# A change to a kernel

A Trainium2 kernel in raw Bass. Each change is traced through the code before it is run; then its result is given, and at the end why.

## The inputs

From the reference program:

~~~python
D_MODEL = 1024
BATCH = 1
SEQ = 512
DEPTH = 1
SSD_HEADDIM = 64
SSD_HEADS = 24
SSD_INNER = SSD_HEADS * SSD_HEADDIM
SSD_GROUPS = 4
SSD_STATE = 128
SSD_CONV = 5
SSD_CHUNK = 128
SSD_BC = 2 * SSD_GROUPS * SSD_STATE
XBC_DIM = SSD_INNER + SSD_BC
S5_GROUP = 16
S5_WIDTH = 768
S5_GROUPS = S5_WIDTH // S5_GROUP
S5_STATE = 64
N_BRANCHES = 2
IN_COLS = SSD_INNER + XBC_DIM + 2 * SSD_HEADS + S5_WIDTH + N_BRANCHES * D_MODEL
SPLITS = (SSD_INNER, SSD_INNER + XBC_DIM, SSD_INNER + XBC_DIM + 2 * SSD_HEADS,
          SSD_INNER + XBC_DIM + 2 * SSD_HEADS + S5_WIDTH)
N_EXPERTS = 16
EXPERT_FF = 2816
CAPACITY_FACTOR = 2
DEEPNORM_ALPHA = (2.0 * DEPTH) ** 0.25
DEEPNORM_BETA = (8.0 * DEPTH) ** -0.25
LN_EPS = 1e-5
RMS_EPS = 1e-5
F32 = jnp.float32
kernel_name = "hybrid_ssd_s5_ec_moe_deepnorm"
~~~

The reference program's inputs, by name, type and shape:

~~~text
x: float32 [1, 512, 1024]
w_in: float32 [1, 1024, 6960]
conv_w: float32 [1, 5, 2560]
conv_b: float32 [1, 2560]
ssd_a_log_f: float32 [1, 24]
ssd_a_log_b: float32 [1, 24]
ssd_dt_bias_f: float32 [1, 24]
ssd_dt_bias_b: float32 [1, 24]
ssd_d: float32 [1, 24]
ssd_norm_g: float32 [1, 1536]
w_out_ssd: float32 [1, 1536, 1024]
s5_a_re_f: float32 [1, 48, 64]
s5_a_im_f: float32 [1, 48, 64]
s5_log_step_f: float32 [1, 48]
s5_a_re_b: float32 [1, 48, 64]
s5_a_im_b: float32 [1, 48, 64]
s5_log_step_b: float32 [1, 48]
s5_b_re: float32 [1, 48, 64, 16]
s5_b_im: float32 [1, 48, 64, 16]
s5_c_re: float32 [1, 48, 16, 64]
s5_c_im: float32 [1, 48, 16, 64]
s5_d: float32 [1, 768]
w_glu_a: float32 [1, 768, 1024]
w_glu_b: float32 [1, 768, 1024]
w_o: float32 [1, 1024, 1024]
ln1_g: float32 [1, 1024]
ln1_b: float32 [1, 1024]
w_router: float32 [1, 1024, 16]
w_e1: float32 [1, 16, 1024, 2816]
w_e3: float32 [1, 16, 1024, 2816]
w_e2: float32 [1, 16, 2816, 1024]
ln2_g: float32 [1, 1024]
ln2_b: float32 [1, 1024]
~~~

## The kernel

This version passes the check below. Parts that the changes do not touch are left out, as marked.

~~~python
from contextlib import ExitStack
import numpy as np
import concourse.bass as bass
from concourse import mybir
F32 = mybir.dt.float32
ALU = mybir.AluOpType
ACT = mybir.ActivationFunctionType
AX = mybir.AxisListType
P = 128
D_MODEL, SEQ = 1024, 512
KT = D_MODEL // P
TT = SEQ // P
HEADS, HEADDIM, GROUPS = 24, 64, 4
HG = HEADS // GROUPS
GI = HG * HEADDIM
INNER = HEADS * HEADDIM
XBC = INNER + 2 * GROUPS * P
CONV = 5
S5_W, S5_K, S5_P = 768, 16, 64
S5_G = S5_W // S5_K
# ... lines 21 to 27 stand in the diff
COL_Z, COL_XBC = 0, INNER
COL_DT = COL_XBC + XBC
COL_U = COL_DT + 2 * HEADS
COL_GA = COL_U + S5_W
COL_GB = COL_GA + D_MODEL
EXPERTS, FF = 16, 2816
CAP = 2 * SEQ // EXPERTS
PAIRS = EXPERTS // 2
BANKS = [(512 * i, min(512, FF - 512 * i)) for i in range(6)]
# ... lines 37 to 40 left out
ALPHA = 2.0 ** 0.25
# ... lines 42 to 48 left out
class Space:
    def __init__(self, arena, at, end):
        self.arena, self.at, self.end = arena, at, end
    def take(self, *shape, parts=P):
        n = int(np.prod(shape))
        v = self.arena[0:parts, self.at:self.at + n]
        self.at += n
        assert self.at <= self.end, (self.at, self.end)
        if len(shape) > 1:
            names = "abcdef"[:len(shape)]
            v = v.rearrange(f"p ({' '.join(names)}) -> p {' '.join(names)}", **dict(zip(names, shape)))
        return v
class Steps:
    def __init__(self, eng, sem):
        self.eng, self.sem, self.n = eng, sem, 0
    def done(self, ins):
        ins.then_inc(self.sem, 1)
        self.n += 1
        return ins
    def wait(self):
        self.eng.wait_ge(self.sem, self.n)
    def link(self, ins):
        self.done(ins)
        self.wait()
def last(ap, n):
    s = list(ap.shape)
    return ap.unsqueeze(len(s)).to_broadcast(s + [n])
def mid2(ap, n):
    return ap.unsqueeze(2).to_broadcast([ap.shape[0], ap.shape[1], n, ap.shape[2]])
def first(ap, n):
    return ap.unsqueeze(1).to_broadcast([ap.shape[0], n, ap.shape[1]])
def weight_slices():
# ... lines 81 to 83 left out
    s += [("w_in", 0, KT, COL_XBC + 512 * i, 512) for i in range(XBC // 512)]
    s += [("w_in", 0, KT, COL_Z + GI * g, GI) for g in range(GROUPS)]
    for n in range(2):
        s += [("glu_b", 0, 6, 512 * n, 512), ("glu_a", 0, 6, 512 * n, 512),
              ("w_out", 0, 6, 512 * n, 512), ("w_out", 6, 6, 512 * n, 512)]
    s += [("w_o", 0, KT, 0, 512), ("w_o", 0, KT, 512, 512)]
# ... lines 90 to 98 stand in the diff
        at += n
        behind.append(max([v for v in range(u) if places[v] < at and places[v] + sizes[v] > places[u]], default=None))
    return places, behind
def encoder(nc, A, out):
    SL = weight_slices()
    GROUPS_E = expert_groups()
    group_at = {g: i for i, g in enumerate(GROUPS_E)}
    unit_size = [2 * FF if g[0] < 2 else BANKS[g[2]][1] // P * D_MODEL for g in GROUPS_E for e in range(2)]
# ... lines 107 to 113 left out
    NW = 2
# ... lines 115 to 119 left out
    toep_dram = nc.dram_tensor("toeplitz_scratch", (S5_W, (2 * T - 1) * S5_K), F32, kind="Internal").ap()
    with ExitStack() as ctx:
        WORDS = 57040
        arena = ctx.enter_context(nc.sbuf_tensor("arena", [P, WORDS], F32))
# ... lines 124 to 137 stand in the diff
        W0 = WORDS - NW * KT * 512
# ... lines 139 to 150 stand in the diff
        vbd = x_nat.rearrange("p a b -> p (a b)").rearrange("p (n g d r c) -> p n g d r c", n=2, g=QB, d=2, r=2)
        U = S.take(GP, NC)
        M = S.take(GP, P)
        vc = S.take(2, QB, 2, 2, (T + 1) * S5_K)
        wc = S.take(QB, 2, 2, T * S5_K)
# ... lines 156 to 164 left out
        eye2, d_diag, d_col = S.take(S5_K, parts=32), S.take(GP, S5_K, parts=32), S.take(GP, parts=32)
# ... lines 166 to 168 left out
        fine, coarse = S.take(2, 2 * GP, FINE), S.take(2, 2 * GP, NC // FINE)
        cos_t, sin_t = S.take(2, QB, NC), S.take(2, QB, NC)
        zr, zi, t1, t2, sr, si = (S.take(QB, NC) for _ in range(6))
        E = Space(arena, S.at, s5_end)
# ... lines 173 to 179 stand in the diff
        gstage = S.take(512)
        ang, ang_half = y5[:, 0:LEVELS * 2 * GP], gstage[:, 0:LEVELS * 2 * GP]
        Z_AHEAD = 2
        S = Space(arena, R.at, top)
        xs = S.take(TT, INNER)
# ... lines 185 to 197 left out
        S = Space(arena, S.at, top)
        dmat, uf, emat, gmat = S.take(HG, P), S.take(HG, P), S.take(HG, P), S.take(2, HG, P)
        S = Space(arena, S2.at - 4 * SEQ, top)
        rhs_f, rhs_b = S.take(HG, P), S.take(HG, P)
        S = Space(arena, late_at, top)
        small_at = S.at
# ... lines 204 to 212 stand in the diff
        sg = S.take(2, 2, TT, 512)
# ... lines 214 to 234 stand in the diff
        sin_done v_ready w_ready rot_angle rot_sin rot_ready gate_ps gate_copied g_stored sg_loaded bd_ready
        toep_ps toep_built toep_stored toep_loaded wT_ps wT_copied F_ps F_read par_ready conv_tap sel_built
        tab_ready X_ready y5_ps y5_copied y5_stored yT5_loaded ysT_ready slice_used dve_step act_step
        pool_step m_cleared maps_cleared xbc_ps xbc_raw conv_done silu_done nat_ps nat_copied z_ps z_silu
# ... lines 239 to 245 stand in the diff
        x_loaded = [sem(f"x_loaded_{i}") for i in range(TT)]
        slice_loaded = [sem(f"slice_loaded_{i}") for i in range(NW)]
# ... lines 248 to 251 left out
        for g in GROUPS_E:
            which, p, j = g
# ... lines 254 to 262 left out
        def _(sp):
# ... lines 264 to 278 left out
            def slices(i0, i1):
                for i in range(i0, i1):
# ... lines 281 to 283 left out
                    src = w_rows[name].rearrange("(k p) n -> p k n", p=P)[:, k0:k0 + nk, c0:c0 + w]
                    sp.dma_start(wring[:, i % NW, 0:nk, 0:w], src).then_inc(slice_loaded[i % NW], 16)
            def toeplitz_blocks(q):
                sp.wait_ge(s.toep_built, q + 1)
                sp.dma_start(toep_dram.rearrange("(g j) w -> j g w", j=2 * S5_K)[:, QB * q:QB * q + QB, :],
                             toep.rearrange("p g i k -> p g (i k)")).then_inc(s.toep_stored, 16)
                sp.wait_ge(s.toep_stored, 16 * (q + 1))
                for b in range(2):
                    for t in range(T):
                        r0 = b * T * S5_K + t * S5_K
                        src = toep_dram.rearrange("(g b j) w -> b j g w", b=2, j=S5_K)[
                            b, :, QB * q:QB * q + QB, (T - 1 - t) * S5_K:(2 * T - 1 - t) * S5_K]
                        sp.dma_start(M[r0:r0 + S5_K, QB * q:QB * q + QB, b * T * S5_K:(b + 1) * T * S5_K], src).then_inc(s.toep_loaded, 16)
            def y_to_dram(q):
                sp.wait_ge(s.y5_copied, q + 1)
                for b in range(2):
                    for t in range(T):
                        r0 = b * T * S5_K + t * S5_K
# ... lines 302 to 307 stand in the diff
                    r0 = b * T * S5_K + t * S5_K
                    sp.dma_start(U[r0:r0 + S5_K], u_dram.rearrange("(g b j) s c -> b s j g c", b=2, j=S5_K)[b, t]).then_inc(s.u_loaded, 16)
            slices(FIRST_GATE + 1, FIRST_GATE + 2)
            sp.wait_ge(s.m_cleared, 1)
# ... lines 312 to 321 left out
            sp.wait_ge(s.gate_ready, (GROUPS - 1) * TT)
            sp.wait_ge(s.y5_stored, 16 * 2 * T * NQ)
            sp.dma_start(ty5, y_dram.rearrange("(n p) t c -> p n (t c)", p=P)).then_inc(s.yT5_loaded, 16)
            slices(FIRST_MIX + 1, FIRST_MIX + 2)
            sp.wait_ge(s.yt_copied, 3 * GROUPS * TT)
            sp.wait_ge(s.g_stored, 16 * GATES)
            for half in range(2):
                for j in range(2):
                    sp.dma_start(sg[:, half, j], g_dram[2 * half + j]).then_inc(s.sg_loaded, 16)
            slices(FIRST_MIX + 2, len(SL))
            sp.wait_ge(s.mix_ps, 1)
# ... lines 333 to 339 stand in the diff
                which, p, j = GROUPS_E[u // 2]
# ... lines 341 to 349 stand in the diff
                sp.dma_start(arena[:, unit_place[u]:unit_place[u] + n_], src).then_inc(unit_loaded[u % LANDINGS], 16)
            for c in range(TT):
                sp.wait_ge(*((s.ln2_ready, c + 1) if c < TT - 1 else (s.ln2_last, 1)))
                sp.dma_start(out[0][P * c:P * c + P], acc[:, c, :]).then_inc(s.out_stored, 16)
            sp.wait_ge(s.out_stored, 16 * TT)
# ... lines 355 to 376 left out
        def _(pool):
# ... lines 378 to 380 left out
            for m, step, op in ((ident, 1, ALU.is_equal), (m_le, 1, ALU.is_ge), (m_gt, -1, ALU.is_gt), (m_ge, -1, ALU.is_ge), (m_lt, 1, ALU.is_gt)):
                pool.affine_select(out=m, in_=ones, pattern=[[step, P]], compare_op=op, fill=0.0, base=0,
                                   channel_multiplier=-step).then_inc(s.consts_ready, 1)
            pool.iota(chunk_no, pattern=[[1, NC]], base=0, channel_multiplier=0,
                      allow_small_or_imprecise_dtypes=True).then_inc(s.consts_ready, 1)
# ... lines 386 to 390 left out
            def rotated(out, x, y, ready=None):
# ... lines 392 to 405 left out
                else:
                    ins.then_inc(ready, 1)
                    n.wait()
# ... lines 409 to 418 left out
            def tables(q, d):
                gs = slice(GP * d + QB * q, GP * d + QB * q + QB)
                if q >= 1:
                    pool.wait_ge(s.X_ready, 2 * (q - 1) + d + 1)
# ... lines 423 to 428 stand in the diff
            for q in range(NQ):
                for d in range(2):
# ... lines 431 to 436 left out
            for i in range(GROUPS * TT):
# ... lines 438 to 443 left out
                pool.tensor_tensor(rhs_b, first(m_ge, HG), last(da[:, c, b], P), ALU.mult).then_inc(s.mats_ready, 1)
                if i == 0:
                    pool.wait_ge(s.silu_done, 20)
                if i >= 1:
                    pool.wait_ge(s.g_ready, i)
# ... lines 449 to 457 stand in the diff
                pool.tensor_tensor(acc[:, c, :], acc[:, c, :], lnrow[:, 1, :], ALU.add).then_inc(s.ln2_ready, 1)
        @block.scalar
        def _(act):
            n = Steps(act, s.act_step)
            def f(out, in_, func, **kw):
                return act.activation(out, in_, func, **kw)
            for d, side in enumerate("fb"):
                act.dma_start(par_raw[:, 3 * d, :], A["s5_a_re_" + side][0].rearrange("(g b) p -> g (b p)", b=2)).then_inc(s.params_loaded, 16)
                act.dma_start(par_raw[:, 3 * d + 1, :], A["s5_a_im_" + side][0].rearrange("(g b) p -> g (b p)", b=2)).then_inc(s.params_loaded, 16)
                act.dma_start(ls_raw[:, d, :], A["s5_log_step_" + side][0].rearrange("(g b) -> g b", b=2)).then_inc(s.params_loaded, 16)
            for r, name in enumerate(("s5_c_re", "s5_c_im")):
                for q in range(GP // 8):
                    for b in range(2):
                        act.dma_start(c_nat[:, q, r, b * S5_P:(b + 1) * S5_P],
# ... lines 472 to 478 stand in the diff
                act.dma_start(dt_bias[:, c], A["ssd_dt_bias_" + side][0].partition_broadcast(P)).then_inc(s.broadcasts_loaded, 16)
                act.dma_start(a_neg[:, c], A["ssd_a_log_" + side][0].partition_broadcast(P)).then_inc(s.broadcasts_loaded, 16)
            act.dma_start(d_row, A["ssd_d"][0].partition_broadcast(P)).then_inc(s.broadcasts_loaded, 16)
            for r, name in enumerate(("s5_b_re", "s5_b_im")):
                act.dma_start(b_raw[:, r], A[name][0].rearrange("(g b) p k -> (b p) g k", b=2)).then_inc(s.b_loaded, 16)
            act.wait_ge(s.par_ready, 1)
            f(small[:, 0], par[:, :, 2, :], ACT.Exp).then_inc(s.step_exp, 1)
            act.wait_ge(s.lr_ready, 1)
            f(small[:, 3], small[:, 1], ACT.Tanh, scale=0.5).then_inc(s.tanh_done, 1)
            act.wait_ge(s.theta_ready, 1)
            f(small[:, 5], small[:, 4], ACT.Sin)
            f(small[:, 6], small[:, 4], ACT.Sin, scale=0.5).then_inc(s.sin_done, 1)
            for c in range(S5_W // P):
                act.wait_ge(s.u_ps, c + 1)
                f(uT[:, c, :].rearrange("p (s c) -> p c s", s=T), ps[:, c % 2, :].rearrange("p (c s) -> p c s", s=T),
                  ACT.Copy).then_inc(s.u_copied, 1)
# ... lines 495 to 530 left out
                act.dma_start(g_dram[t // TT, :, t % TT, :], gstage).then_inc(s.g_stored, 16)
            act.wait_ge(s.maps_cleared, 3)
# ... lines 533 to 538 stand in the diff
            f(e_cs[:, :, 0:H], seg[:, 0], ACT.Exp)
            f(e_cs[:, :, H:2 * H], seg[:, 1], ACT.Exp)
            f(w_end[:, :, 0:H], seg[:, 2], ACT.Exp)
            f(w_end[:, :, H:2 * H], seg[:, 3], ACT.Exp)
            f(e_all, ps[:, 6, 0:8 * H].rearrange("p (c h) -> p c h", c=TT), ACT.Exp).then_inc(s.seg_exp, 1)
# ... lines 544 to 562 left out
            for b in range(XBC // 512 + 1):
# ... lines 564 to 570 left out
                for j in range(4):
                    i = 4 * (b - 1) + j
                    if 0 <= i < 16:
                        act.wait_ge(s.nat_ps, i + 1)
                        src = ps[:, 2 + i % 2, :].rearrange("p (c w) -> p c w", c=TT)
# ... lines 576 to 598 left out
            def y_copied(i):
                g, c = divmod(i, TT)
                act.wait_ge(s.yt_ps, i + 1)
                for j in range(3):
                    f(yT[:, 3 * g + j, P * c:P * c + P], ps[:, 1, P * j:P * (j + 1)], ACT.Copy,
                      scale=norm_g[:, 3 * g + j:3 * g + j + 1]).then_inc(s.yt_copied, 1)
# ... lines 605 to 608 left out
            for i in range(GROUPS * TT):
# ... lines 610 to 618 left out
                elif c == TT - 2:
                    act.wait_ge(s.yT5_loaded, 16)
                    for k in range(S5_W // P):
                        f(ysT[:, k, :].rearrange("p (c s) -> p c s", s=T), ty5[:, k, :].rearrange("p (s c) -> p c s", s=T),
                          ACT.Copy).then_inc(s.ysT_ready, 1)
# ... lines 624 to 632 left out
            def mix_transposed(c):
                for j in range(2):
                    act.wait_ge(s.mixT_ps, 2 * c + j + 1)
                    if c >= 2:
                        act.wait_ge(s.wo_ps, 2 * (c - 1))
                    f(mixT[:, c % 2, 4 * j:4 * j + 4, :].rearrange("p a b -> p (a b)"), ps[:, 2 * j, :], ACT.Copy).then_inc(s.mixT_copied, 1)
# ... lines 639 to 672 stand in the diff
                    f(hid[:, c0:c0 + w], ps[:, i, 0:w], ACT.Silu).then_inc(s.silu_half, 1)
            def hidden_columns(p, banks):
                for i in banks:
                    c0, w = BANKS[i]
                    act.wait_ge(s.hidT_ps, 6 * p + i + 1)
                    f(hid[:, c0:c0 + w], ps[:, i, 0:w], ACT.Copy).then_inc(s.hidT_copied, 1)
            def expert_rows(p):
                for j in range(2 if p + 1 < PAIRS else 1):
                    act.wait_ge(s.y_ps, 2 * p + j + 1)
# ... lines 682 to 691 stand in the diff
                    token_columns(p + 1)
                expert_rows(p)
            for c in range(TT):
                act.wait_ge(s.ln2_var, c + 1)
                f(mv[:, c, 2:3], mv[:, c, 1:2], ACT.Sqrt, bias=eps_col).then_inc(s.ln2_std, 1)
                if c < TT - 1:
                    act.wait_ge(s.ln2_rows, 2 * c + 2)
                    act.wait_ge(s.ln2_scale, c + 1)
                    f(acc[:, c, :], acc[:, c, :], ACT.Copy, scale=mv[:, c, 3:4]).then_inc(s.ln2_scaled, 1)
        @block.tensor
        def _(pe):
            def mm(out, lhsT, rhs, a, z):
                return pe.matmul(out, lhsT, rhs, start=a, stop=z)
# ... lines 705 to 724 left out
            def parameters_transposed():
                pe.wait_ge(s.params_loaded, 16 * PARAMS)
                pe.wait_ge(s.ls_filled, 1)
                for r in range(2):
                    for q in range(GP // 8):
                        pe.transpose(ps[:, 2 + r, P * q:P * q + P], c_nat[:, q, r, :], ident)
# ... lines 731 to 738 stand in the diff
                    w, i0 = slice_wait(), i
                if i == 1:
# ... lines 741 to 752 left out
            def gate(t, bank):
# ... lines 754 to 756 left out
                for k in range(KT):
                    r = mm(ps[:, bank, :], xT[:, k, P * c:P * c + P], gate_w[0][:, k, :], k == 0, k == KT - 1)
                r.then_inc(s.gate_ps, 1)
# ... lines 760 to 765 stand in the diff
                mm(ps[:, 5, 96 * i:96 * i + 96].rearrange("p (c h) -> p c h", c=TT), m, da[:, :, c0:c0 + H], True, True)
            mm(ps[:, 6, 0:8 * H].rearrange("p (c h) -> p c h", c=TT), ones, da, True, True).then_inc(s.seg_ps, 1)
            def toeplitz(q):
# ... lines 769 to 772 left out
                for d in range(2):
                    i0 = 0 if d == 0 else S5_K
                    for g in range(QB):
                        at = (d * QB + g) * 64
# ... lines 777 to 827 left out
            for b in range(XBC // 512 + 1):
# ... lines 829 to 839 left out
                for j in range(4):
                    i = 4 * (b - 1) + j
                    if 0 <= i < 16:
# ... lines 843 to 845 left out
                        src = xc[:, j, :] if i < 12 else bT[:, i - 12, :]
# ... lines 847 to 951 left out
            def mix_transposed(c):
# ... lines 953 to 955 left out
                else:
                    pe.wait_ge(s.mixT_copied, 2 * c)
                for j in range(2):
                    for k in range(4):
# ... lines 960 to 966 stand in the diff
                if c >= 2:
                    pe.wait_ge(s.wo_read, 2 * (c - 1))
                for j in range(2):
                    if c == 0:
# ... lines 971 to 1005 stand in the diff
                for e in range(2):
                    u = 2 * group_at[g] + e
# ... lines 1008 to 1027 stand in the diff
                            if k == 0 and which:
                                pe.wait_ge(s.silu_half, 6 * p + i + 1)
                            for e in range(2):
                                at = FF * (k % 2) + c0
                                r = mm(ps[64 * e:64 * e + 64, i, 0:n_], xin[:, k, 64 * e:64 * e + 64], w[e][:, at:at + n_], k == 0, k == KT - 1)
                            if k == KT - 1:
                                r.then_inc(s.up_ps, 1)
# ... lines 1035 to 1059 left out
            def scatter(p):
                for k in range(2 * TT):
# ... lines 1062 to 1066 left out
                    mm(ps[:, 6 + k % 2, :], selgT[:, c, :], ye[:, 512 * j:512 * j + 512], True, True).then_inc(s.sc_ps, 1)
            def gates_transposed(p):
                pe.wait_ge(s.sel_ready, p + 1)
                pe.wait_ge(s.hidT_copied, 6 * p + 3)
                for k in range(TT):
                    r = pe.transpose(ps[:, 2, P * k:P * k + P], selg[:, k].rearrange("p a b -> p (a b)"), ident)
                r.then_inc(s.selT_ps, 1)
# ... lines 1074 to 1082 stand in the diff
                up(p, 1)
                turn(p)
                if p:
# ... lines 1086 to 1090 left out
                else:
                    pe.wait_ge(s.hidT_copied, 6 * PAIRS)
# ... lines 1093 to 1103 left out
        def _(dve):
            n = Steps(dve, s.dve_step)
            tt, ts, stt = dve.tensor_tensor, dve.tensor_scalar, dve.scalar_tensor_tensor
# ... lines 1107 to 1125 left out
            def maps(q):
# ... lines 1127 to 1133 left out
                for d in range(2):
# ... lines 1135 to 1146 left out
                    else:
                        ins.then_inc(s.v_ready, 1)
                        n.wait()
# ... lines 1150 to 1155 left out
            dve.wait_ge(s.params_loaded, 16 * PARAMS)
            for d in range(2):
                r = dve.tensor_copy(par_raw[:, 3 * d + 2, :].rearrange("g (b p) -> g b p", b=2), last(ls_raw[:, d, :], S5_P))
            r.then_inc(s.ls_filled, 1)
            dve.wait_ge(s.vec_ps, 1)
            for r in range(2):
                n.done(dve.tensor_copy(c_map[:, r].rearrange("p g k -> p (g k)"), ps[:, 2 + r, 0:GP * S5_K]))
# ... lines 1163 to 1169 stand in the diff
            n.wait()
            n.done(tt(d_diag, first(eye2, GP), last(d_col, S5_K), ALU.mult))
            a_re, a_im = par[:, :, 0, :], par[:, :, 1, :]
# ... lines 1173 to 1355 left out
            for i in range(GROUPS * TT):
# ... lines 1357 to 1378 left out
                dve.tensor_tensor_reduce(out=y0, in0=ty[:, 3], in1=ty[:, 3], scale=1.0, scalar=0.0, op0=ALU.mult, op1=ALU.add,
                                         accum_out=rms[:, i % 2, 0:1]).then_inc(s.gate_ready, 1)
# ... lines 1381 to 1389 left out
            for hf in range(2):
# ... lines 1391 to 1398 left out
                for c in range(TT):
# ... lines 1400 to 1406 left out
                    tt(o, o, tmix, ALU.add).then_inc(s.mix_ready, 1)
            def moments(x, c, ready):
                for j in range(2):
                    n.done(dve.bn_stats(stats[:, j, :], x[:, 512 * j:512 * j + 512]))
                n.wait()
                dve.bn_aggr(mv[:, c, 0:2], stats).then_inc(ready, 1)
            def centred(x, out, c):
# ... lines 1414 to 1451 stand in the diff
                    dve.wait_ge(s.xin_ps, 2 * p)
                    dve.wait_ge(s.selT_ps, p)
                tt(sel, numbers, last(slotv[:, :, 2 * p:2 * p + 2], CAP), ALU.is_equal).then_inc(s.sel_built, 1)
                dve.wait_ge(s.sel_built, p + 1)
                tt(selg, sel, last(aff[:, :, 2 * p:2 * p + 2], CAP), ALU.mult).then_inc(s.sel_ready, 1)
            def hidden(p):
                for i, (c0, w) in enumerate(BANKS):
                    dve.wait_ge(s.silu_half, 6 * p + i + 1)
                    dve.wait_ge(s.up_ps, 12 * p + 6 + i + 1)
# ... lines 1461 to 1511 left out
~~~

## The check

Each version is built for the chip and then run in the instruction-level simulator with its race detector on. The run must end, and the outputs must be finite and agree with the reference within bounds. A version can fail by a data race, a semaphore race, a deadlock, NaN or inf, wrong values, a read of memory that it has not written, or a refusal by the build. The simulator fills memory that was never written with NaN and refuses most reads of bytes that still belong to an earlier tile.

## Change 1, to the kernel above

~~~diff
--- before.py
+++ after.py
@@ -21,7 +21,7 @@
 GP = S5_G // 2
 T = 4
 NC = SEQ // T
-PARAMS = 22
+PARAMS = 24
 QB = 4
 NQ = GP // QB
 FINE = 16
@@ -90,9 +90,13 @@
     return s
 def expert_groups():
     return [g for p in range(PAIRS) for g in [(w, p, j) for w in range(2) for j in range(ROW_BLOCKS)] + [(2, p, j) for j in range(BLOCKS)]]
-def ring_places(sizes, start, end):
+def ring_places(sizes, start, end, aside):
     at, places, behind = start, [], []
     for u, n in enumerate(sizes):
+        if u in aside:
+            places.append(aside[u])
+            behind.append(None)
+            continue
         if at + n > end:
             at = start
         places.append(at)
@@ -124,14 +128,14 @@
         ps = ctx.enter_context(nc.psum_tensor("ps", [P, 8, 512], F32))
         def sem(name):
             return ctx.enter_context(nc.semaphore(name))
-        C = Space(arena, 0, 2300)
+        C = Space(arena, 0, 2316)
         ident, eps_col = C.take(P), C.take(1)
         late_at = C.at
         m_le, m_gt, m_ge, m_lt, ones = (C.take(P) for _ in range(5))
         chunk_no = C.take(NC)
         conv_w, conv_b = C.take(XBC // P, CONV), C.take(XBC // P)
         dt_bias, a_neg = C.take(2 * HEADS), C.take(2 * HEADS)
-        d_row, norm_g = C.take(HEADS), C.take(INNER // P)
+        d_row, norm_g, ln1_cols = C.take(HEADS), C.take(INNER // P), C.take(2, KT)
         dtime = C.take(TT, 2 * HEADS)
         da, w_end, e_cs, e_all = (C.take(TT, 2 * HEADS) for _ in range(4))
         C0 = C.at
@@ -139,12 +143,13 @@
         wring = Space(arena, W0, WORDS).take(NW, KT, 512)
         R = Space(arena, C0, W0)
         xT = R.take(KT, SEQ)
-        top = W0 - KT * EXPERTS - S5_W // P * SEQ - INNER // P * SEQ
+        router_words = 2 * KT * EXPERTS + 2 * EXPERTS
+        top = W0 - router_words - S5_W // P * SEQ - INNER // P * SEQ
         H = Space(arena, top, W0)
         yT = H.take(INNER // P, SEQ)
         s5_end = H.at
         ysT = H.take(S5_W // P, SEQ)
-        w_r = H.take(KT, EXPERTS)
+        w_r, logit_rows = H.take(2, KT, EXPERTS), H.take(2, EXPERTS)
         uT = ysT
         S = Space(arena, R.at, s5_end)
         x_nat = S.take(TT, D_MODEL)
@@ -173,7 +178,7 @@
         b_raw, c_nat = E.take(2, GP, S5_K), E.take(GP // 8, 2, P)
         par_raw = E.take(6, P, parts=GP)
         ls_raw = E.take(2, 2, parts=GP)
-        vec_a, vec_b, vec_d = E.take(P, parts=120), E.take(P, parts=INNER // P), E.take(2 * S5_K, parts=GP)
+        vec_a, vec_b, vec_d = E.take(P, parts=120), E.take(P, parts=INNER // P + 2 * KT), E.take(2 * S5_K, parts=GP)
         rot_flat = [rot[:, r].rearrange("p l d g -> p (l d g)") for r in range(2)]
         X = S.take(2, 2, 2, QB, NC)
         y5 = S.take(QB * NC)
@@ -204,9 +209,10 @@
         mix = S.take(TT, D_MODEL)
         mixT = S.take(2, KT, P)
         mix_end = S.at
+        aside_at = S.at
         x_res = S.take(TT, D_MODEL)
+        lnrow = S.take(2, D_MODEL)
         h = S.take(TT, D_MODEL)
-        lnrow = S.take(2, D_MODEL)
         stats, mv = S.take(2, 6), S.take(TT, 4)
         hT = S.take(KT, P)
         ring_at = S.at
@@ -214,21 +220,27 @@
         sg_u = S.take(TT, 512)
         tmix = S.take(512)
         m_bank = ((0, 2, 3, 4), (1, 5, 6, 7))
+        def x_bank(c, j):
+            return 0 if c == TT - 1 and j else 1
         o_bank = ((3, 4), (6, 7))
         acc = x_res
-        unit_place, unit_behind = ring_places(unit_size, ring_at, WORDS)
+        ASIDE = 7
+        unit_place, unit_behind = ring_places(unit_size, ring_at, WORDS, {ASIDE: aside_at})
         S = Space(arena, small_at, mix_end)
         slot_no = S.take(CAP)
-        logit, ex_t = S.take(TT, EXPERTS), S.take(TT, EXPERTS)
-        sm = S.take(4, TT)
-        top8 = S.take(CAP // 8, 8, parts=EXPERTS)
         aff, slotv = S.take(TT, EXPERTS), S.take(TT, EXPERTS)
+        S3 = Space(arena, S.at, small_at + D_MODEL)
+        logit, ex_t = S3.take(TT, EXPERTS), S3.take(TT, EXPERTS)
+        sm = S3.take(3, TT)
+        top64 = S3.take(2, CAP, parts=EXPERTS)
+        threshold = S3.take(1, parts=EXPERTS)
+        work = S3.take(2 * P, parts=EXPERTS)
+        ones_l, m_le_l = S3.take(P), S3.take(P)
+        over = Space(arena, S3.at, mix_end).take(TT, 2, EXPERTS)
+        hid = S.take(FF)
         sel, selg = S.take(TT, 2, CAP), S.take(TT, 2, CAP)
         selgT = S.take(TT, P)
         xin = S.take(KT, P)
-        S3 = Space(arena, S.at, mix_end)
-        affT, work, cum = (S3.take(SEQ, parts=EXPERTS) for _ in range(3))
-        hid = S.take(FF)
         ye = hT.rearrange("p a b -> p (a b)")
         names = """b_loaded params_loaded broadcasts_loaded consts_ready xT_ps xT_copied vec_ps u_ps u_copied u_stored u_loaded
         dt_ps dt_abs dt_exp dt_ln da_ready seg_ps seg_exp ls_filled step_exp lr_ready tanh_done theta_ready
@@ -239,7 +251,8 @@
         xw_ready st_ps carried cb_ps segm_ps segm_exp mats_ready g_ready yd_ps y_read gate_ready rms_sqrt
         yn_ready yt_ps yt_copied mix_ps mix_sig mix_read glu_done mix_ready mixT_ps mixT_copied wo_ps wo_read
         var_ready std_ready h_ready xres_loaded ln_loaded hT_ps hT_copied wr_loaded logit_ps max_ready
-        rexp_done aff_ready affT_ps affT_copied slotT_ready slot_ps slots_ready sel_ready xin_ps xin_copied
+        rexp_done aff_ready affT_ps late_consts threshold_ready threshold_ps over_ready slot_ps wr_scaled rows_ps
+        sel_ready xin_ps xin_copied
         selT_ps selT_copied up_ps silu_half hid_ready hidT_ps hidT_copied y_ps ye_copied sc_ps acc_added group_used ln2_var
         ln2_std ln2_rows ln2_scale ln2_scaled ln2_ready ln2_last out_stored""".split()
         sems = {n: sem(n) for n in names}
@@ -302,6 +315,7 @@
                         dst = y_dram.rearrange("(g b k) t c -> b t k g c", b=2, k=S5_K)[b, t, :, QB * q:QB * q + QB, :]
                         sp.dma_start(dst, y5[r0:r0 + S5_K].rearrange("p (g c) -> p g c", g=QB)).then_inc(s.y5_stored, 16)
             slices(0, FIRST_GATE + 1)
+            sp.dma_start(w_r[:, 0], A["w_router"][0].rearrange("(k p) e -> p k e", p=P)).then_inc(s.wr_loaded, 16)
             sp.wait_ge(s.u_stored, 16 * (S5_W // P))
             for b in range(2):
                 for t in range(T):
@@ -333,7 +347,6 @@
             sp.dma_start(x_res, A["x"][0].rearrange("(t p) d -> p t d", p=P)).then_inc(s.xres_loaded, 16)
             for i, name in enumerate(("ln1_g", "ln1_b")):
                 sp.dma_start(lnrow[:, i, :], A[name][0].partition_broadcast(P)).then_inc(s.ln_loaded, 16)
-            sp.dma_start(w_r, A["w_router"][0].rearrange("(k p) e -> p k e", p=P)).then_inc(s.wr_loaded, 16)
             w_e = [A["w_e1"][0], A["w_e3"][0], A["w_e2"][0]]
             sp.wait_ge(s.mix_ready, 2 * TT)
             for u, n_ in enumerate(unit_size):
@@ -341,9 +354,11 @@
                 w = w_e[which][2 * p + u % 2]
                 rows = (256 * j, 2) if which < 2 else (BANKS[j][0], BANKS[j][1] // P)
                 src = w[rows[0]:rows[0] + P * rows[1]].rearrange("(p k) d -> p (k d)", k=rows[1])
-                if unit_place[u] + n_ > W0 - KT * EXPERTS and unit_behind[u] is None:
+                if u == ASIDE:
+                    sp.wait_ge(s.h_ready, TT)
+                elif unit_place[u] + n_ > W0 - router_words and unit_behind[u] is None:
                     sp.wait_ge(s.wo_ps, 2 * TT)
-                    sp.wait_ge(s.logit_ps, TT)
+                    sp.wait_ge(s.max_ready, TT)
                 freed = [v for v in (unit_behind[u], u - LANDINGS) if v is not None and v >= 0]
                 if freed:
                     sp.wait_ge(*group_released[GROUPS_E[max(freed) // 2]])
@@ -423,6 +438,10 @@
                 rotated([x[:, d].rearrange("p g (j i) -> p g j i", i=FINE) for x in (cos_t, sin_t)],
                         [mid2(fine[:, r, gs, :], NC // FINE) for r in range(2)],
                         [last(coarse[:, r, gs, :], FINE) for r in range(2)], s.tab_ready)
+            pool.wait_ge(s.par_ready, 1)
+            pool.wait_ge(s.wr_loaded, 16)
+            n.link(pool.tensor_tensor(w_r[:, 1], w_r[:, 0], last(ln1_cols[:, 1], EXPERTS), ALU.mult))
+            pool.tensor_tensor(w_r[:, 0], w_r[:, 0], last(ln1_cols[:, 0], EXPERTS), ALU.mult).then_inc(s.wr_scaled, 1)
             pool.wait_ge(s.rot_ready, 1)
             powers(fine, 0)
             powers(coarse, FINE.bit_length() - 1)
@@ -449,9 +468,12 @@
                 pool.tensor_tensor(uf, first(m_le, HG), last(dtime[:, c, f], P), ALU.mult)
                 n.link(pool.tensor_tensor(dmat, first(m_ge, HG), last(dtime[:, c, b], P), ALU.mult))
                 pool.tensor_tensor(dmat, dmat, uf, ALU.add).then_inc(s.mats_ready, 1)
-            pool.wait_ge(s.wo_ps, 2 * TT)
+            pool.wait_ge(s.mixT_ps, 2)
+            n.link(pool.memset(ones_l, 1.0))
+            pool.affine_select(out=m_le_l, in_=ones_l, pattern=[[1, P]], compare_op=ALU.is_ge, fill=0.0, base=0,
+                               channel_multiplier=-1).then_inc(s.late_consts, 1)
             pool.iota(slot_no, pattern=[[1, CAP]], base=1, channel_multiplier=0,
-                      allow_small_or_imprecise_dtypes=True).then_inc(s.slots_ready, 1)
+                      allow_small_or_imprecise_dtypes=True).then_inc(s.late_consts, 1)
             pool.wait_ge(s.ln_loaded, 64)
             for c in range(TT - 1):
                 pool.wait_ge(s.ln2_scaled, c + 1)
@@ -472,7 +494,10 @@
                                        A[name][0].rearrange("(g b) k p -> b g k p", b=2)[b, 8 * q:8 * q + 8]).then_inc(s.params_loaded, 16)
             act.dma_start(vec_a[0:100], A["conv_w"][0].rearrange("k (t p) -> (k t) p", p=P)).then_inc(s.params_loaded, 16)
             act.dma_start(vec_a[100:120], A["conv_b"][0].rearrange("(t p) -> t p", p=P)).then_inc(s.params_loaded, 16)
-            act.dma_start(vec_b, A["ssd_norm_g"][0].rearrange("(t p) -> t p", p=P)).then_inc(s.params_loaded, 16)
+            r0 = 0
+            for name, rows in (("ssd_norm_g", INNER // P), ("ln1_g", KT), ("ln1_b", KT)):
+                act.dma_start(vec_b[r0:r0 + rows], A[name][0].rearrange("(t p) -> t p", p=P)).then_inc(s.params_loaded, 16)
+                r0 += rows
             act.dma_start(vec_d, A["s5_d"][0].rearrange("(g j) -> g j", j=2 * S5_K)).then_inc(s.params_loaded, 16)
             for d, side in enumerate("fb"):
                 c = slice(d * HEADS, (d + 1) * HEADS)
@@ -533,6 +558,8 @@
             block_diagonal(0)
             for t in range(EARLY):
                 gate(t, t % 2)
+            act.wait_ge(s.rows_ps, 1)
+            n.done(f(logit_rows.rearrange("p r e -> p (r e)"), ps[:, 7, 0:2 * EXPERTS], ACT.Copy))
             act.wait_ge(s.seg_ps, 1)
             H = HEADS
             seg = ps[:, 5, 0:16 * H].rearrange("p (k c h) -> p k c h", k=4, c=TT)
@@ -639,34 +666,35 @@
             def deviation(c):
                 act.wait_ge(s.var_ready, c + 1)
                 f(mv[:, c, 2:3], mv[:, c, 1:2], ACT.Sqrt, bias=eps_col).then_inc(s.std_ready, 1)
-            def h_transposed(c):
+            def x_transposed(c):
                 for j in range(2):
                     act.wait_ge(s.hT_ps, 2 * c + j + 1)
                     if c >= 1:
                         act.wait_ge(s.logit_ps, c)
-                    f(hT[:, 4 * j:4 * j + 4, :].rearrange("p a b -> p (a b)"), ps[:, 1, :], ACT.Copy).then_inc(s.hT_copied, 1)
-            for c in range(TT + 3):
-                if 3 <= c:
-                    h_transposed(c - 3)
+                    f(hT[:, 4 * j:4 * j + 4, :].rearrange("p a b -> p (a b)"), ps[:, x_bank(c, j), :], ACT.Copy).then_inc(s.hT_copied, 1)
+            def exponents(c):
+                act.wait_ge(s.max_ready, c + 1)
+                f(ex_t[:, c, :], logit[:, c, :], ACT.Exp, scale=-1.0, bias=sm[:, 0, c:c + 1], accum_out=sm[:, 1, c:c + 1]).then_inc(s.rexp_done, 1)
+            for c in range(TT + 1):
                 if c < TT:
                     mix_transposed(c)
-                if 2 <= c < TT + 2:
-                    deviation(c - 2)
-            act.wait_ge(s.h_ready, TT)
-            for i, name in enumerate(("ln2_g", "ln2_b")):
-                act.dma_start(lnrow[:, i, :], A[name][0].partition_broadcast(P)).then_inc(s.ln_loaded, 16)
-            act.wait_ge(s.max_ready, 1)
-            for c in range(TT):
-                r = f(ex_t[:, c, :], logit[:, c, :], ACT.Exp, bias=sm[:, 1, c:c + 1], accum_out=sm[:, 2, c:c + 1])
-            r.then_inc(s.rexp_done, 1)
-            act.wait_ge(s.affT_ps, 1)
-            f(affT, ps[0:EXPERTS, 3, :], ACT.Copy).then_inc(s.affT_copied, 1)
-            act.wait_ge(s.slot_ps, 1)
-            f(slotv, ps[:, 4, 0:TT * EXPERTS].rearrange("p (c e) -> p c e", c=TT), ACT.Copy).then_inc(s.slots_ready, 1)
+                if c >= 2:
+                    x_transposed(c - 2)
+                    exponents(c - 2)
+                if c >= 1:
+                    deviation(c - 1)
+            x_transposed(TT - 1)
+            exponents(TT - 1)
             def token_columns(p):
                 for j in range(2):
                     act.wait_ge(s.xin_ps, 2 * p + j + 1)
                     f(xin[:, 4 * j:4 * j + 4, :].rearrange("p a b -> p (a b)"), ps[:, j, :], ACT.Copy).then_inc(s.xin_copied, 1)
+            def first_token_columns():
+                act.wait_ge(s.xin_ps, 1)
+                f(xin[:, 0:2, :].rearrange("p a b -> p (a b)"), ps[:, 6, 0:2 * P], ACT.Copy).then_inc(s.xin_copied, 1)
+                act.wait_ge(s.xin_ps, 2)
+                n.link(f(xin[:, 2:6, :].rearrange("p a b -> p (a b)"), ps[:, 7, :], ACT.Copy))
+                f(xin[:, 6:8, :].rearrange("p a b -> p (a b)"), ps[:, 6, 0:2 * P], ACT.Copy).then_inc(s.xin_copied, 1)
             def gated(p):
                 for i, (c0, w) in enumerate(BANKS):
                     act.wait_ge(s.up_ps, 12 * p + i + 1)
@@ -682,10 +710,14 @@
                     if p >= 1:
                         act.wait_ge(s.sc_ps, 2 * TT * p)
                     f(ye[:, 512 * j:512 * j + 512], ps[:, 6 + j, :], ACT.Copy).then_inc(s.ye_copied, 1)
-            token_columns(0)
+            first_token_columns()
             for p in range(PAIRS):
                 gated(p)
                 hidden_columns(p, range(6))
+                if p == 0:
+                    act.wait_ge(s.up_ps, 12)
+                    for i, name in enumerate(("ln2_g", "ln2_b")):
+                        act.dma_start(lnrow[:, i, :], A[name][0].partition_broadcast(P)).then_inc(s.ln_loaded, 16)
                 act.wait_ge(s.selT_ps, p + 1)
                 f(selgT.rearrange("p a b -> p (a b)"), ps[:, 2, :], ACT.Copy).then_inc(s.selT_copied, 1)
                 if p + 1 < PAIRS:
@@ -731,8 +763,8 @@
                 for i in range(6):
                     pe.transpose(ps[:, 4, GP * i:GP * i + GP], par_raw[:, i, :], ident[0:GP, 0:GP])
                 pe.transpose(ps[:, 4, 144:264], vec_a, ident[0:120, 0:120])
-                pe.transpose(ps[:, 4, 264:276], vec_b, ident[0:12, 0:12])
-                pe.transpose(ps[0:2 * S5_K, 4, 276:300], vec_d, ident[0:GP, 0:GP]).then_inc(s.vec_ps, 1)
+                pe.transpose(ps[:, 4, 264:292], vec_b, ident[0:28, 0:28])
+                pe.transpose(ps[0:2 * S5_K, 4, 292:316], vec_d, ident[0:GP, 0:GP]).then_inc(s.vec_ps, 1)
             pe.wait_ge(s.xT_copied, KT)
             for i in range(S5_W // P):
                 if i in U_SLICES:
@@ -760,6 +792,10 @@
             pe.wait_ge(s.u_copied, 6)
             for t in range(2):
                 gate(t, t % 2)
+            pe.wait_ge(s.wr_scaled, 1)
+            for k in range(KT):
+                r = mm(ps[:, 7, 0:2 * EXPERTS].rearrange("p (r e) -> p r e", r=2), ones, w_r[:, :, k, :], k == 0, k == KT - 1)
+            r.then_inc(s.rows_ps, 1)
             pe.wait_ge(s.da_ready, 1)
             H = HEADS
             for i, (m, c0) in enumerate(((m_le, 0), (m_ge, H), (m_gt, 0), (m_lt, H))):
@@ -960,7 +996,7 @@
                         kk = 4 * j + k
                         r = pe.transpose(ps[:, 2 * j, P * k:P * k + P], mix[:, c, P * kk:P * kk + P], ident)
                     r.then_inc(s.mixT_ps, 1)
-            def out_product(c):
+            def out_product(c, between, late):
                 pe.wait_ge(s.mixT_copied, 2 * (c + 1))
                 if c == 1:
                     pe.wait_ge(s.mix_read, 4 * TT)
@@ -971,35 +1007,60 @@
                         w_o.append(slice_wait())
                     for k in range(KT):
                         r = mm(ps[:, o_bank[c % 2][j], :], mixT[:, c % 2, k, :], w_o[j][:, k, :], k == 0, k == KT - 1)
+                        if c and j and k == 3:
+                            late(c - 1)
                     r.then_inc(s.wo_ps, 1)
+                    if c and not j:
+                        between(c - 1)
+            def x_transposed(c, j):
+                pe.wait_ge(s.wo_read, 2 * c + j + 1)
+                if 2 * c + j >= 1:
+                    pe.wait_ge(s.hT_copied, 2 * c + (j if x_bank(c, j) else 0))
+                if not x_bank(c, j):
+                    pe.wait_ge(s.mixT_copied, 2 * TT)
+                for k in range(4):
+                    kk = 4 * j + k
+                    r = pe.transpose(ps[:, x_bank(c, j), P * k:P * k + P], x_res[:, c, P * kk:P * kk + P], ident)
+                r.then_inc(s.hT_ps, 1)
             def router(c):
-                pe.wait_ge(s.h_ready, c + 1)
-                for j in range(2):
-                    if 2 * c + j >= 1:
-                        pe.wait_ge(s.hT_copied, 2 * c + j)
-                    for k in range(4):
-                        kk = 4 * j + k
-                        r = pe.transpose(ps[:, 1, P * k:P * k + P], h[:, c, P * kk:P * kk + P], ident)
-                    r.then_inc(s.hT_ps, 1)
-                pe.wait_ge(s.hT_copied, 2 * (c + 1))
-                pe.wait_ge(s.wr_loaded, 16)
                 for k in range(KT):
-                    r = mm(ps[:, 5, EXPERTS * c:EXPERTS * c + EXPERTS], hT[:, k, :], w_r[:, k, :], k == 0, k == KT - 1)
+                    if k % 4 == 0:
+                        pe.wait_ge(s.hT_copied, 2 * c + k // 4 + 1)
+                    r = mm(ps[:, 5, EXPERTS * c:EXPERTS * c + EXPERTS], hT[:, k, :], w_r[:, 0, k, :], k == 0, k == KT - 1)
                 r.then_inc(s.logit_ps, 1)
-            for c in range(TT + 3):
-                if 3 <= c:
-                    router(c - 3)
+            def affinities_transposed(c):
+                pe.wait_ge(s.aff_ready, c + 1)
+                if c == 0:
+                    pe.wait_ge(s.mixT_copied, 2 * TT)
+                pe.transpose(ps[0:EXPERTS, 2, P * c:P * c + P], aff[:, c, :], ident).then_inc(s.affT_ps, 1)
+            def between(c):
+                if c == TT - 2:
+                    affinities_transposed(0)
+                    affinities_transposed(1)
+                x_transposed(c, 1)
+            for c in range(TT + 1):
                 if c < TT:
                     mix_transposed(c)
-                if 1 <= c <= TT:
-                    out_product(c - 1)
-            pe.wait_ge(s.aff_ready, 1)
+                if c >= 2:
+                    x_transposed(c - 2, 0)
+                if c >= 1:
+                    out_product(c - 1, between, router)
+            x_transposed(TT - 1, 0)
+            x_transposed(TT - 1, 1)
+            router(TT - 1)
+            affinities_transposed(2)
+            affinities_transposed(3)
+            pe.wait_ge(s.threshold_ready, 1)
+            pe.wait_ge(s.max_ready, TT)
+            pe.transpose(ps[:, 5, 0:EXPERTS], threshold.to_broadcast([EXPERTS, P]), ident[0:EXPERTS, 0:EXPERTS]).then_inc(s.threshold_ps, 1)
+            pe.wait_ge(s.late_consts, 2)
+            pe.wait_ge(s.over_ready, 2)
+            counts = ps[:, 3, 0:TT * 2 * EXPERTS].rearrange("p (c o e) -> p c o e", c=TT, o=2)
+            mm(counts, m_le_l, over, True, False)
+            for c in range(1, TT):
+                mm(counts[:, c:], ones_l, over[:, 0:TT - c], False, False)
             for c in range(TT):
-                r = pe.transpose(ps[0:EXPERTS, 3, P * c:P * c + P], aff[:, c, :], ident)
-            r.then_inc(s.affT_ps, 1)
-            pe.wait_ge(s.slotT_ready, 1)
-            for c in range(TT):
-                r = pe.transpose(ps[:, 4, EXPERTS * c:EXPERTS * c + EXPERTS], cum[:, P * c:P * c + P], ident[0:EXPERTS, 0:EXPERTS])
+                r = mm(counts[:, :, 1, :], ones_l, first(over[:, c, 0, :], TT), False, c == TT - 1)
             r.then_inc(s.slot_ps, 1)
             def weights(g):
                 pair = []
@@ -1008,20 +1069,33 @@
                     pe.wait_ge(unit_loaded[u % LANDINGS], 16 * (u // LANDINGS + 1))
                     pair.append(arena[:, unit_place[u]:unit_place[u] + unit_size[u]])
                 return pair
+            def gathered(o, kk):
+                cols = [h[:, c, 256 * (kk // 2):256 * (kk // 2) + 256].rearrange("q (p t) -> q t p", t=2)[:, kk % 2, :] for c in range(TT)]
+                for c in range(TT):
+                    r = mm(o, cols[c], sel[:, c].rearrange("p a b -> p (a b)"), c == 0, c == TT - 1)
+                return r
+            def first_gather(blocks):
+                for kk in blocks:
+                    if kk == 0:
+                        pe.wait_ge(s.sel_built, 1)
+                        pe.wait_ge(s.h_ready, TT)
+                        pe.wait_ge(s.wo_read, 2 * TT)
+                    at = P * ((kk - 2) % 4) if kk >= 2 else P * kk
+                    r = gathered(ps[:, 7 if 2 <= kk < 6 else 6, at:at + P], kk)
+                    if kk == 1 or kk == KT - 1:
+                        r.then_inc(s.xin_ps, 1)
             def gather(p):
                 pe.wait_ge(s.sel_built, p + 1)
                 for j in range(2):
-                    if p >= 1:
-                        pe.wait_ge(s.hidT_copied, 6 * (p - 1) + j + 1)
+                    pe.wait_ge(s.hidT_copied, 6 * (p - 1) + j + 1)
                     for k in range(4):
-                        for c in range(TT):
-                            kk = 4 * j + k
-                            cols = h[:, c, 256 * (kk // 2):256 * (kk // 2) + 256].rearrange("q (p t) -> q t p", t=2)
-                            r = mm(ps[:, j, P * k:P * k + P], cols[:, kk % 2, :],
-                                   sel[:, c].rearrange("p a b -> p (a b)"), c == 0, c == TT - 1)
+                        r = gathered(ps[:, j, P * k:P * k + P], 4 * j + k)
                     r.then_inc(s.xin_ps, 1)
             def up(p, which):
                 for j in range(ROW_BLOCKS):
+                    if p == 0 and which == 0 and j == 1:
+                        first_gather(range(3, KT))
+                        pe.wait_ge(s.xin_copied, 2)
                     w = weights((which, p, j))
                     for k in (2 * j, 2 * j + 1):
                         for i, (c0, n_) in enumerate(BANKS):
@@ -1074,9 +1148,9 @@
             def sums_so_far(c):
                 for j in range(2):
                     mm(ps[:, 2 * c + j, :], ident, acc[:, c, 512 * j:512 * j + 512], True, False)
-            gather(0)
+            first_gather(range(3))
             for p in range(PAIRS):
-                pe.wait_ge(s.xin_copied, 2 * p + 2)
+                pe.wait_ge(s.xin_copied, 2 * p + 2 if p else 1)
                 if p:
                     pe.wait_ge(s.selT_copied, p)
                 up(p, 0)
@@ -1163,7 +1237,8 @@
             n.done(dve.tensor_copy(conv_w, ps[:, 4, 144:244].rearrange("p (k t) -> p t k", k=CONV)))
             n.done(dve.tensor_copy(conv_b, ps[:, 4, 244:264]))
             n.done(dve.tensor_copy(norm_g, ps[:, 4, 264:276]))
-            n.done(dve.tensor_copy(d_col, ps[0:32, 4, 276:300]))
+            n.done(dve.tensor_copy(d_col, ps[0:32, 4, 292:316]))
+            n.done(dve.tensor_copy(ln1_cols.rearrange("p a b -> p (a b)"), ps[:, 4, 276:292]))
             n.done(tt(eye2, ident[0:32, 0:16], ident[0:32, 16:32], ALU.add))
             dve.tensor_copy(par.rearrange("p a b c -> p (a b c)"), ps[:, 4, 0:6 * GP]).then_inc(s.par_ready, 1)
             dve.wait_ge(s.par_ready, 1)
@@ -1414,38 +1489,67 @@
                 n.link(stt(out, x, mv[:, c, 0:1], lnrow[:, 0, :], ALU.subtract, ALU.mult))
             def normed(out, c):
                 return stt(out, out, mv[:, c, 3:4], lnrow[:, 1, :], ALU.mult, ALU.add)
+            def residual(c, j):
+                dve.wait_ge(s.wo_ps, 2 * c + j + 1)
+                stt(x_res[:, c, 512 * j:512 * j + 512], x_res[:, c, 512 * j:512 * j + 512], ALPHA,
+                    ps[:, o_bank[c % 2][j], :], ALU.mult, ALU.add).then_inc(s.wo_read, 1)
+            def logits(c):
+                lg = logit[:, c, :]
+                dve.wait_ge(s.logit_ps, c + 1)
+                n.link(stt(lg, logit_rows[:, 0, :], mv[:, c, 0:1], ps[:, 5, EXPERTS * c:EXPERTS * c + EXPERTS], ALU.mult, ALU.subtract))
+                n.link(stt(lg, lg, mv[:, c, 3:4], logit_rows[:, 1, :], ALU.mult, ALU.subtract))
+                dve.tensor_reduce(sm[:, 0, c:c + 1], lg, AX.X, ALU.min).then_inc(s.max_ready, 1)
+            def affinities(c):
+                dve.wait_ge(s.rexp_done, c + 1)
+                n.link(dve.reciprocal(sm[:, 2, c:c + 1], sm[:, 1, c:c + 1]))
+                ts(aff[:, c, :], ex_t[:, c, :], sm[:, 2, c:c + 1], None, ALU.mult).then_inc(s.aff_ready, 1)
+            def greatest(i):
+                dve.wait_ge(s.affT_ps, 2 * i + 2)
+                src = ps[0:EXPERTS, 2, 256 * i:256 * i + 256]
+                for r in range(CAP // 8):
+                    best = top64[:, i, 8 * r:8 * r + 8]
+                    n.link(dve.max(best, src))
+                    if r + 1 < CAP // 8:
+                        n.link(dve.match_replace(work, best, src, -1.0))
+                        src = work
+            def deviation_inverse(c):
+                dve.wait_ge(s.std_ready, c + 1)
+                n.link(dve.reciprocal(mv[:, c, 3:4], mv[:, c, 2:3]))
             dve.wait_ge(s.xres_loaded, 16)
             dve.wait_ge(s.ln_loaded, 32)
+            n.wait()
             for c in range(TT):
-                for j in range(2):
-                    dve.wait_ge(s.wo_ps, 2 * c + j + 1)
-                    r = stt(x_res[:, c, 512 * j:512 * j + 512], x_res[:, c, 512 * j:512 * j + 512], ALPHA,
-                            ps[:, o_bank[c % 2][j], :], ALU.mult, ALU.add)
-                    r.then_inc(s.wo_read, 1)
+                residual(c, 0)
+                if c == TT - 1:
+                    greatest(0)
+                if c >= 1:
+                    logits(c - 1)
+                    affinities(c - 1)
+                residual(c, 1)
                 dve.wait_ge(s.wo_read, 2 * c + 2)
                 moments(x_res[:, c, :], c, s.var_ready)
                 dve.wait_ge(s.var_ready, c + 1)
+                deviation_inverse(c)
+                if c == TT - 1:
+                    logits(c)
                 centred(x_res[:, c, :], h[:, c, :], c)
-                dve.wait_ge(s.std_ready, c + 1)
-                n.link(dve.reciprocal(mv[:, c, 3:4], mv[:, c, 2:3]))
-                normed(h[:, c, :], c).then_inc(s.h_ready, 1)
-            dve.wait_ge(s.logit_ps, TT)
-            lg = ps[:, 5, 0:TT * EXPERTS].rearrange("p (c e) -> p c e", c=TT)
-            n.done(dve.tensor_copy(logit, lg))
-            n.link(dve.tensor_reduce(sm[:, 0, :], lg, AX.X, ALU.max))
-            ts(sm[:, 1, :], sm[:, 0, :], -1.0, None, ALU.mult).then_inc(s.max_ready, 1)
-            dve.wait_ge(s.rexp_done, 1)
-            n.link(dve.reciprocal(sm[:, 3, :], sm[:, 2, :]))
-            tt(aff, ex_t, last(sm[:, 3, :], EXPERTS), ALU.mult).then_inc(s.aff_ready, 1)
-            dve.wait_ge(s.affT_copied, 1)
-            for r in range(CAP // 8):
-                src = affT if r == 0 else work
-                n.link(dve.max(top8[:, r, :], src))
-                n.link(dve.match_replace(work, top8[:, r, :], src, -1.0))
-            n.link(tt(affT, affT, work, ALU.not_equal))
-            n.link(dve.tensor_tensor_scan(work, affT, affT, 0.0, ALU.add, ALU.bypass))
-            tt(cum, work, affT, ALU.mult).then_inc(s.slotT_ready, 1)
-            dve.wait_ge(s.slots_ready, 2)
+                if c < TT - 1:
+                    normed(h[:, c, :], c).then_inc(s.h_ready, 1)
+            affinities(TT - 1)
+            greatest(1)
+            n.link(tt(top64[:, 0], top64[:, 0], top64[:, 1, ::-1], ALU.max))
+            dve.tensor_reduce(threshold, top64[:, 0], AX.X, ALU.min).then_inc(s.threshold_ready, 1)
+            dve.wait_ge(s.threshold_ps, 1)
+            limit = first(ps[:, 5, 0:EXPERTS], TT)
+            tt(over[:, :, 0, :], aff, limit, ALU.is_gt).then_inc(s.over_ready, 1)
+            tt(over[:, :, 1, :], aff, limit, ALU.is_equal).then_inc(s.over_ready, 1)
+            normed(h[:, TT - 1, :], TT - 1).then_inc(s.h_ready, 1)
+            dve.wait_ge(s.slot_ps, 1)
+            dve.wait_ge(s.over_ready, 2)
+            counts = ps[:, 3, 0:TT * 2 * EXPERTS].rearrange("p (c o e) -> p c o e", c=TT, o=2)
+            n.link(tt(over, over, counts, ALU.mult))
+            n.link(tt(slotv, over[:, :, 0, :], over[:, :, 1, :], ALU.add))
+            dve.wait_ge(s.late_consts, 2)
             def selection(p):
                 numbers = slot_no.unsqueeze(1).unsqueeze(1).to_broadcast([P, TT, 2, CAP])
                 if p >= 1:
~~~

### Trace

1. Hunks in diff order.
- `PARAMS` 22 to 24; `ring_places` gains `aside`.
- `C` ends at 2316; `ln1_cols` added.
- `router_words`, `w_r` doubled, `logit_rows`; `vec_b` 28 rows.
- `lnrow` moved before `h`; `aside_at`, `x_bank`, `ASIDE = 7`; new late layout (`S3`, `over`, `hid`).
- New semaphores.
- SP: earlier router load, new unit waits.
- Pool: scales `w_r`, builds `ones_l`, `m_le_l`, `slot_no`.
- ACT: ln1 vectors, `logit_rows` from bank 7, `x_transposed`, `exponents`, `first_token_columns`, ln2 load moved.
- PE: bank 4 columns, bank 7 sums, router on `x_res`, threshold (bank 5), `counts` (bank 3), `first_gather` (banks 6, 7).
- DVE: `ln1_cols`, per-chunk logits, merged top 64, `over`, `slotv`.

2. Constants. One parameter DMA becomes three, so 24 agrees. `C` sums to 129 + 640 + 128 + 120 + 96 + 24 + 12 + 16 + 192 + 768 = 2125 words, under 2316. `vec_b` has 12 + 16 = 28 rows, columns 264:292, and `vec_d` 292:316; the DVE reads match. `top` drops by 160 words; the lines taking space under it are partly left out.

3. Is `ln1_cols` written before Pool reads it? The copy precedes the `par` copy that raises `par_ready`, on the same DVE queue; Pool waits `par_ready` 1 and `wr_loaded` 16. The wait names a later instruction of the writing engine. Pool links its first product before overwriting `w_r[:, 0]`. PE waits `wr_scaled`, ACT waits `rows_ps`. Other early users of bank 7 are left out.

4. Late layout, words from `small_at`: `slot_no` 0-64, `aff` 64-128, `slotv` 128-192, `logit` 192-256, `ex_t` 256-320, `sm` 320-332, `top64` 332-460, `threshold` 460, `work` 461-717, `ones_l` 717-845, `m_le_l` 845-973, all inside `mix[:, 0]` (0-1024). PE reads `mix[:, 0]` up to `mixT_ps` 2, which Pool waits for. DVE reaches `logits(0)` after `wo_ps` 3, which follows those transposes. `over` (973-1101) enters `mix[:, 1]` and is written after `threshold_ps`, long past it. `sel` starts at 3008, `xin` ends 5568 of 6144, over `mixT`; ACT writes `xin` after `xin_ps`, whose matmuls follow every `out_product`.

5. Does the interleaving deadlock? PE trip c=2: `x_transposed(0, 0)` needs `wo_read` 1; `out_product(1)` j=0 gives `wo_ps` 3; `x_transposed(0, 1)` needs `wo_read` 2, `hT_copied` 1; `router(0)` needs `hT_copied` 2. ACT trip 2 does `mix_transposed(2)` (`wo_ps` 2), then both copies. DVE `logits(0)` follows `logit_ps` 1, ACT `exponents(0)` follows, then `residual(1, 1)`, `var_ready` 2, `deviation(1)`. Trip 4: `affinities_transposed(1)` needs `aff_ready` 2, raised in DVE chunk 2, after `exponents(1)` in ACT trip 3. `greatest(0)` needs `affT_ps` 2, raised right after `wo_ps` 7. ACT order `deviation(3)`, `x_transposed(3)`, `exponents(3)` meets DVE `deviation_inverse(3)`, `logits(3)`, `affinities(3)`. No cycle appears.

6. Bank 5. `router(c)` writes while `logits(c-1)` may read? For c=1: router(1) waits `hT_copied` 3, behind `x_transposed(1, 1)`'s earlier wait on `wo_read` 4 on PE; `residual(1, 1)` follows `logits(0)` on DVE, whose PSUM read was linked. Router(3) stands behind `wo_read` 8, after `logits(2)`. The threshold write waits `max_ready` 4. Router(c) sits inside the open group of an `o_bank` bank, but its `start` clears bank 5 only, as the Trainium skill page "PSUM — Partial Sum Buffer" limits that flag to the output's bank.

7. Banks 0, 1, 2. Bank 1 rewrites wait `hT_copied` 2c+j. `x_transposed(3, 1)` uses bank 0 after `mixT_copied` 8. Bank 2 transposes 2 and 3 stand behind `wo_read` 8, after `greatest(0)`, all linked; `greatest(1)` waits `affT_ps` 4. `hT` overwrites wait `logit_ps` c. ACT's `sm[:, 1]` accumulate is read after `rexp_done`.

8. Arithmetic. `logit_rows` hold G = sum of gW and B = sum of bW. `lg = G*mean - psum`, then `lg*rstd - B`, the negated logit; its minimum is the negated maximum; `Exp(scale=-1, bias)` gives the softmax numerator. Merging two descending lists by `max(a, reversed b)` yields the top 64; its minimum is the threshold. `counts` is 128 columns in bank 3 (free since `wo_read` 6): one `start`, then accumulations over set bits. Greater entries get ranks, ties get ranks after all greater ones, so slots run 1 to 64. Operands hold one PSUM input each.

9. ASIDE. Unit 7 is group (0, 0, 3), so 5632 words at `aside_at`: `x_res` 4096 plus 1536 words of `lnrow`, short of `h`. SP waits `h_ready` 4, raised by `normed(h[:, 3])`, after `centred(3)` and `logits(3)`, which follows PE's `x_res` transposes. The ln2 load waits `up_ps` 12, past the last read of unit 7 (`up_ps` 6). Who refills `acc`, which is `x_res`, is left out, and with it the order against unit 7.

10. `first_gather`. kk 0, 1 go to bank 6 columns 0:256; `xin_ps` 1 at kk=1; kk 2 goes to bank 7 at 0. PE waits `xin_copied` 1, runs `up` j=0 on `xin[:, 0:2]`, then kk 3, 4, 5 go to bank 7, and kk 6, 7 to bank 6 at 0 and 128, after the ACT copy. `xin_ps` 2 at kk=7. ACT copies bank 7 to `xin[:, 2:6]`, bank 6 to `xin[:, 6:8]`; counts return to 2 per pair.

11. Removed waits. The old `gather(0)` wrote banks 0 and 1; `up(0, 0)` writes banks 0 to 5 with bank 3 holding `counts` and bank 5 the threshold. It stands behind `sel_built` 1, raised after the linked `over * counts`, which followed `over_ready` 2. `hid` (192-3008) is written after `up_ps`, past all `S3` uses. `y` writes into banks 6, 7 follow `xin_copied` 2.

12. Same-engine neighbours. `logits(0)` reads `mv[:, 0, 3:4]`, linked. `normed(3)` follows a linked `centred`. `selection` reads `slotv` (linked) and `aff` (ordered through `threshold_ps`). The two `over` writes are disjoint. The ACT `logit_rows` copy uses `n.done`; DVE reads it far later through `std_ready`. The Pool `iota` beside `affine_select` touches separate bytes, and both waits on `late_consts` ask the full 2.

13. Weighing. No printed line gives a certain fault. The open points are unseen lines: early bank 7 use, the refill of `acc`, and the builder's acceptance of the reversed slice and the broadcast transpose input. The riskiest new access is the unit 7 DMA over `x_res` and `lnrow`, closed by `sp.wait_ge(s.h_ready, TT)` and `act.wait_ge(s.up_ps, 12)`. The forecast is a pass, with a data race the next candidate.

Verdict before the run: it passes the check (chance of passing: 62 in 100).

### Result

The version passed the check. It also gave the right result on a Trainium2 chip.

## Why change 1 passed

A near version failed with a data race:

~~~text
PsumBankConflict: PSUM bank conflict (core 0): Activation READ(ps) and the earlier PE WRITE(ps) both use PSUM bank 6, partitions 0-31, and nothing orders them: the earlier instruction is PE instruction #1677 and engine Activation is only synchronized with PE instructions through #1673.
Prior Instruction I-4381 :  PE Matmult out=[dt.float32@ps_set+3328:[[4096, 128], [1, 128]]] in=[dt.float32@arena_set+3521:[[57040, 128], [1, 128]], dt.float32@arena_set+15745:[[57040, 128], [2, 128]]] start_tensor_calc=False stop_tensor_calc=True tile_size=(128, 128) tile_position=(0, 0) 
[cut]
~~~

From that version to this one:

~~~diff
--- before.py
+++ after.py
@@ -694,7 +694,6 @@
                 f(xin[:, 0:2, :].rearrange("p a b -> p (a b)"), ps[:, 6, 0:2 * P], ACT.Copy).then_inc(s.xin_copied, 1)
                 act.wait_ge(s.xin_ps, 2)
-                n.done(f(xin[:, 2:4, :].rearrange("p a b -> p (a b)"), ps[:, 6, 2 * P:], ACT.Copy))
-                n.wait()
-                f(xin[:, 4:8, :].rearrange("p a b -> p (a b)"), ps[:, 7, :], ACT.Copy).then_inc(s.xin_copied, 1)
+                n.link(f(xin[:, 2:6, :].rearrange("p a b -> p (a b)"), ps[:, 7, :], ACT.Copy))
+                f(xin[:, 6:8, :].rearrange("p a b -> p (a b)"), ps[:, 6, 0:2 * P], ACT.Copy).then_inc(s.xin_copied, 1)
             def gated(p):
                 for i, (c0, w) in enumerate(BANKS):
@@ -1082,5 +1081,6 @@
                         pe.wait_ge(s.h_ready, TT)
                         pe.wait_ge(s.wo_read, 2 * TT)
-                    r = gathered(ps[:, 6 + kk // 4, P * (kk % 4):P * (kk % 4) + P], kk)
+                    at = P * ((kk - 2) % 4) if kk >= 2 else P * kk
+                    r = gathered(ps[:, 7 if 2 <= kk < 6 else 6, at:at + P], kk)
                     if kk == 1 or kk == KT - 1:
                         r.then_inc(s.xin_ps, 1)
~~~

The tight spot is `first_gather`. PE raises `xin_ps` at `kk == 1` and goes straight on to kk=2, while ACT, released by `act.wait_ge(s.xin_ps, 1)`, copies `ps[:, 6, 0:2 * P]`.

The near version wrote `ps[:, 6 + kk // 4, P * (kk % 4):...]`, so kk=2 landed in bank 6, columns 256:384. The message names that write. `ps_set+3328` is 6 × 512 + 256, and #1677 lies four matmuls after #1673, one block of `TT` matmuls past the increment. The ACT read is that first copy: it is ACT's only read of bank 6 between its waits on `xin_ps` 1 and `xin_ps` 2. The columns are disjoint, but the message counts the bank. The Trainium skill page "PSUM — Partial Sum Buffer" agrees: two engines on one bank and quadrant at once collide, even at different addresses.

This version writes `ps[:, 7 if 2 <= kk < 6 else 6, at:at + P]`, so kk=2 goes to bank 7 while ACT reads bank 6. Blocks 6 and 7 return to bank 6 only behind `pe.wait_ge(s.xin_copied, 2 * p + 2 if p else 1)`, which waits for that copy; dropping this wait is not run. ACT's two later copies, of bank 7 and of bank 6 again, wait for `xin_ps` 2, raised at `kk == KT - 1`.

The trace in hindsight. Step 10 held the deciding facts, kk=2 in bank 7 and kk 6, 7 after the ACT copy, but never tested kk=2 against ACT's read of bank 6. Step 13 ranked unit 7 as riskiest instead.

Two steps slip. Step 8, "free since `wo_read` 6": bank 3's last residual read, `residual(2, 0)`, raises `wo_read` 5. Step 6, "Router(c) sits inside the open group": true for c = 0 to 2, while `router(TT - 1)` runs after every `out_product`.

Steps 2, 3, 9 and 11 rested partly on left-out lines. The build settles the space, the reversed slice and the broadcast transpose; the race detector found nothing at early bank 7 or the `acc` refill.

To carry over. When a change signals a PSUM reader part-way through a run of matmuls, list the bank of every matmul issued after the increment. None may share the bank and quadrant being read, even at other columns, until PE has waited for that read.
